# A change to a kernel

A Trainium2 kernel in Tile. Each change is traced through the code before it is run; then its result is given, and at the end why.

## The inputs

From the reference program:

~~~python
D_MODEL = 1024
BATCH = 1
SEQ = 512
DEPTH = 2
HEAD_DIM = 64
BLOCK = 128
LRU_WIDTH = D_MODEL // 2
LRU_BLOCKS = 8
LRU_BLOCK = LRU_WIDTH // LRU_BLOCKS
CONV_WIDTH = 4
LRU_C = 8.0
FOX_HEADS = (D_MODEL // 2) // HEAD_DIM
DIL_HEADS = (D_MODEL // 2) // HEAD_DIM
DIL_PATTERN = ((128, 1), (512, 4), (2048, 16))
SWA_Q_HEADS = (D_MODEL // 2) // HEAD_DIM
SWA_KV_HEADS = 2
SWA_WINDOW = 128
MEM_LEN = 256
XA_HEADS = 4
XA_HEAD_DIM = D_MODEL // XA_HEADS
D_FF = 4 * D_MODEL
ROPE_THETA = 10000.0
EPS = 1e-6
N_EVEN = (DEPTH + 1) // 2
N_ODD = DEPTH // 2
FOX_W = FOX_HEADS * HEAD_DIM
DIL_W = DIL_HEADS * HEAD_DIM
SWA_QW = SWA_Q_HEADS * HEAD_DIM
SWA_KW = SWA_KV_HEADS * HEAD_DIM
AB_IN = 2 * LRU_WIDTH + 3 * FOX_W + FOX_HEADS
AB_MIX = LRU_WIDTH + FOX_W
CD_IN = 3 * DIL_W + SWA_QW + 2 * SWA_KW
CD_MIX = DIL_W + SWA_QW
kernel_name = "hybrid_rglru_fox_dilated_swa_trunk"
_drawn_inputs = setup_inputs
def setup_inputs(seed: int = 0) -> dict:
    key = jax.random.key(seed)
    ks = iter(jax.random.split(key, 40))
    f32 = jnp.float32
    def nrm(shape, scale):
        return scale * jax.random.normal(next(ks), shape, f32)
    def gain(shape):
        return 1.0 + 0.05 * jax.random.normal(next(ks), shape, f32)
    a8 = jax.random.uniform(next(ks), (N_EVEN, LRU_WIDTH), f32, 0.9, 0.999)
    a0 = a8 ** (1.0 / LRU_C)
    lru_lambda = jnp.log(a0) - jnp.log1p(-a0)
    return {
        "x": nrm((BATCH, SEQ, D_MODEL), 1.0),
        "mem": nrm((BATCH, MEM_LEN, D_MODEL), 1.0),
        "ab_norm": gain((N_EVEN, D_MODEL)),
        "ab_w_in": nrm((N_EVEN, D_MODEL, AB_IN), D_MODEL ** -0.5),
        "ab_conv_w": nrm((N_EVEN, CONV_WIDTH, LRU_WIDTH), CONV_WIDTH ** -0.5),
        "ab_conv_b": nrm((N_EVEN, LRU_WIDTH), 0.05),
        "lru_w_a": nrm((N_EVEN, LRU_BLOCKS, LRU_BLOCK, LRU_BLOCK), LRU_BLOCK ** -0.5),
        "lru_b_a": nrm((N_EVEN, LRU_WIDTH), 0.05),
        "lru_w_i": nrm((N_EVEN, LRU_BLOCKS, LRU_BLOCK, LRU_BLOCK), LRU_BLOCK ** -0.5),
        "lru_b_i": nrm((N_EVEN, LRU_WIDTH), 0.05),
        "lru_lambda": lru_lambda,
        "fox_b_f": jax.random.uniform(next(ks), (N_EVEN, FOX_HEADS), f32, 1.0, 4.0),
        "ab_w_out": nrm((N_EVEN, AB_MIX, D_MODEL), AB_MIX ** -0.5),
        "cd_norm": gain((N_ODD, D_MODEL)),
        "cd_w_in": nrm((N_ODD, D_MODEL, CD_IN), D_MODEL ** -0.5),
        "cd_sink": nrm((N_ODD, SWA_Q_HEADS), 0.5),
        "cd_w_out": nrm((N_ODD, CD_MIX, D_MODEL), CD_MIX ** -0.5),
        "xa_norm": gain((DEPTH, D_MODEL)),
        "xa_mem_norm": gain((DEPTH, D_MODEL)),
        "xa_w_q": nrm((DEPTH, D_MODEL, D_MODEL), D_MODEL ** -0.5),
        "xa_w_kv": nrm((DEPTH, D_MODEL, 2 * D_MODEL), D_MODEL ** -0.5),
        "xa_w_o": nrm((DEPTH, D_MODEL, D_MODEL), D_MODEL ** -0.5),
        "mlp_norm": gain((DEPTH, D_MODEL)),
        "mlp_w_up": nrm((DEPTH, D_MODEL, D_FF), D_MODEL ** -0.5),
        "mlp_w_down": nrm((DEPTH, D_FF, D_MODEL), D_FF ** -0.5),
        "final_norm": gain((D_MODEL,)),
    }
def setup_inputs(seed=0):
    import zlib
    import numpy as np
    out = dict(_drawn_inputs(seed))
    spreads = {}
    factors = {'lru_b_a': 8.0,
     'lru_b_i': 8.0,
     'cd_norm': 4.137,
     'cd_sink': 37.099,
     'xa_norm': 8.0,
     'xa_mem_norm': 5.948}
    for name, (base, spread) in spreads.items():
        noise = np.random.default_rng([zlib.crc32(name.encode()), seed]).standard_normal(out[name].shape)
        drawn = base * np.exp(spread * noise) if base else spread * noise
        out[name] = __import__('jax').numpy.asarray(drawn.astype(out[name].dtype))
    for name, factor in factors.items():
        out[name] = (out[name] * factor).astype(out[name].dtype)
    return out
~~~

## The kernel

This version passes the check below. Parts that the changes do not touch are left out, as marked.

~~~python
import math
from contextlib import ExitStack
import numpy as np
import concourse.bass as bass
import concourse.tile as tile
from concourse import mybir
F32 = mybir.dt.float32
F32R = mybir.dt.float32r
BF16 = mybir.dt.bfloat16
AF = mybir.ActivationFunctionType
ALU = mybir.AluOpType
AX = mybir.AxisListType
PSUM = bass.MemoryType.PSUM
S = 512
D = 1024
MEM = 256
EPS = 1e-6
NEG = -1e30
_COLS = {}
_N = 0
for _name, _w in [
    ("ab_norm", 8), ("cd_norm", 8), ("xa_norm", 16), ("xa_mem_norm", 16), ("mlp_norm", 16),
    ("final_norm", 8), ("conv_w", 16), ("conv_b", 4), ("b_a", 4), ("b_i", 4), ("lam", 4),
    ("b_f", 8), ("sink", 8),
]:
    _COLS[_name] = _N
    _N += _w
NPAR = _N
def build(ctx, tc, a):
    nc = tc.nc
    V, A, G, T, SY = nc.vector, nc.scalar, nc.gpsimd, nc.tensor, nc.sync
    cst = ctx.enter_context(tc.tile_pool(name="cst", bufs=1))
    big = ctx.enter_context(tc.tile_pool(name="big", bufs=1))
    wp = ctx.enter_context(tc.tile_pool(name="wp", bufs=3))
    wk = ctx.enter_context(tc.tile_pool(name="wk", bufs=1))
    sm = ctx.enter_context(tc.tile_pool(name="sm", bufs=4))
    psm = ctx.enter_context(tc.tile_pool(name="psm", bufs=4, space=PSUM))
    pss = ctx.enter_context(tc.tile_pool(name="pss", bufs=2, space=PSUM))
    pst = ctx.enter_context(tc.tile_pool(name="pst", bufs=1, space=PSUM))
    BUFS = {"hgh": 8, "hgl": 8, "acth": 8, "actl": 8, "qkh": 4, "qkl": 4, "v": 4,
            "kv": 8, "pth": 4, "ptl": 4}
    cnt = [0]
    def t2k(tag, dt=F32, shape=None):
        cnt[0] += 1
        return wk.tile(shape or [128, 512], dt, tag=tag, name=f"{tag}_{cnt[0]}", bufs=BUFS[tag])
    def pair_v():
        t = t2k("v", F32R, [128, 1024])
        return t[:, :512], t[:, 512:]
    def pmm():
        cnt[0] += 1
        return psm.tile([128, 512], F32, tag="mm", name=f"mm_{cnt[0]}", bufs=3)
    def psc():
        cnt[0] += 1
        return pss.tile([128, 512], F32, tag="s", name=f"s_{cnt[0]}", bufs=2)
    def ptr():
        cnt[0] += 1
        return pst.tile([128, 512], F32, tag="t", name=f"t_{cnt[0]}", bufs=2)
    def ppv():
        cnt[0] += 1
        return pst.tile([128, 512], F32, tag="pv", name=f"pv_{cnt[0]}", bufs=1)
    def small(w, tag="sm", bufs=6, dt=F32):
        cnt[0] += 1
        return sm.tile([128, w], dt, tag=f"{tag}{w}", name=f"{tag}_{cnt[0]}", bufs=bufs)
    par = cst.tile([128, NPAR], F32, name="par")
    SY.dma_start(out=par, in_=a["par"])
    def col(name, i):
        c = _COLS[name] + i
        return par[:, c:c + 1]
    hT = big.tile([128, 8, S], F32, name="hT")
    started = []
    fraw = cst.tile([128, 8, 8], F32, name="fraw")
    first = wp.tile([128, 1024], F32, tag="wr", name="wr_first", bufs=2)
    for e in range(8):
        SY.dma_start(out=hT[:, e, :], in_=a["xT"][e * 128:(e + 1) * 128, :])
        if e == 4:
            SY.dma_start(out=fraw, in_=a["f_w"])
        if e in (0, 2):
            c = slice(e * 256, e * 256 + 512)
            SY.dma_start(out=first[:, c], in_=a["ab_w_in"][0][:, c])
    ident = cst.tile([128, 128], F32, name="ident")
    SY.dma_start(out=ident, in_=a["ident"])
    ones = cst.tile([128, 2], F32R, name="ones")
    G.memset(ones.bitcast(F32), 1.0)
    warm = small(4, tag="warm", bufs=1)
    A.activation(out=warm[:, 0:2], in_=ones.bitcast(F32), func=AF.Exp)
    ready, now = {}, [0.0]
    def step(c, f, need=(), give=()):
        return (c, f, need, give)
    def emit(s):
        c, f, need, give = s
        now[0] = max([now[0], *(ready[x] for x in need)])
        f()
        now[0] += c
        for x, late in give:
            ready[x] = now[0] + late
    def run(steps):
        for s in steps:
            emit(s)
    def merge(*lists):
        tot = [max(sum(s[0] for s in x), 1e-9) for x in lists]
        at = [0] * len(lists)
        done = [0.0] * len(lists)
        while True:
            left = [i for i in range(len(lists)) if at[i] < len(lists[i])]
            if not left:
                return
            when = {i: max([0.0, *(ready.get(x, 1e9) for x in lists[i][at[i]][2])]) for i in left}
            can = [i for i in left if when[i] <= now[0]]
            if can:
                i = min(can, key=lambda i: (done[i] + 0.5 * lists[i][at[i]][0]) / tot[i])
            else:
                i = min(left, key=lambda i: when[i])
                assert when[i] < 1e8, lists[i][at[i]][2]
            s = lists[i][at[i]]
            at[i] += 1
            done[i] += s[0]
            emit(s)
    def hi_lo(hi, lo, src, scale=None):
        if scale is None:
            A.activation(out=hi, in_=src, func=AF.Copy)
            V.tensor_tensor(out=lo, in0=src, in1=hi.bitcast(F32), op=ALU.subtract)
        else:
            A.activation(out=hi, in_=src, func=AF.Copy, scale=scale)
            V.scalar_tensor_tensor(out=lo, in0=src, scalar=scale, in1=hi.bitcast(F32),
                                   op0=ALU.mult, op1=ALU.subtract)
    def chunk(src):
        cnt[0] += 1
        i = cnt[0]
        started.append(i)
        with tc.high_priority(100 if len(started) > 4 else 0):
            raw = wp.tile([128, 1024], F32, tag="wr", name=f"wr_{i}", bufs=2)
            h = wp.tile([128, 1024], F32R, tag="wh", name=f"wh_{i}", bufs=3)
            lo = wp.tile([128, 1024], F32R, tag="wl", name=f"wl_{i}", bufs=3)
            SY.dma_start(out=raw, in_=src)
            hi_lo(h, lo, raw)
        return h, lo
    def mm3(ps, wh, wl, xh, xl, start, stop):
        T.matmul(ps, lhsT=wh, rhs=xh, start=start, stop=False)
        T.matmul(ps, lhsT=wh, rhs=xl, start=False, stop=False)
        T.matmul(ps, lhsT=wl, rhs=xh, start=False, stop=stop)
    def proj(src, xs, after, n=S, ks=range(8), need=(), give=(), bank=None):
        st = {}
        def f(k):
            def g():
                if not st:
                    st["ps"] = (bank or pmm)()[:, :n]
                    st["w"] = [c.rearrange("p (k m) -> p k m", k=8) for c in (src if type(src) is tuple else chunk(src))]
                h, lo = st["w"]
                mm3(st["ps"], h[:, k, :], lo[:, k, :], xs[k][0], xs[k][1], k == ks[0], k == ks[-1])
                if k == ks[-1]:
                    after(st["ps"])
            return g
        return [step(0.65 * n / S, f(k), need[k] if len(need) == 8 else need if k == ks[0] else (), give if k == ks[-1] else ()) for k in ks]
    def proj2(src, xs, k0, afters, need=(), banks=None):
        st = {}
        def f(e, k):
            def g():
                if "w" not in st:
                    st["w"] = [c.rearrange("p (e k m) -> p e k m", e=2, k=4) for c in chunk(src)]
                if k == 0:
                    st[e] = (banks[e] if banks else pmm)()
                h, lo = st["w"]
                x = xs[k0 + k]
                mm3(st[e], h[:, e, k, :], lo[:, e, k, :], x[0], x[1], k == 0, k == 3)
                if k == 3:
                    afters[e](st[e])
            return g
        return [step(0.65, f(e, k), need[k] if need else ()) for e in range(2) for k in range(4)]
    def proj_v(srcs, xs, out, nb, store, give=()):
        st = {}
        def f(kk, k2):
            def g():
                if not st:
                    st["ps"] = [pmm() for _ in range(min(nb, 3))] + [psc() for _ in range(nb - 3)]
                if k2 == 0:
                    st["w"] = [c.rearrange("p (k m) -> p k m", k=2) for c in chunk(srcs[kk])]
                h, lo = st["w"]
                k = 2 * kk + k2
                for b in range(nb):
                    c = slice(b * 128, (b + 1) * 128)
                    xh, xl = xs[k][0][:, c], xs[k][1][:, c]
                    T.matmul(st["ps"][b], lhsT=xh, rhs=h[:, k2, :], start=k == 0, stop=False)
                    T.matmul(st["ps"][b], lhsT=xh, rhs=lo[:, k2, :], start=False, stop=False)
                    T.matmul(st["ps"][b], lhsT=xl, rhs=h[:, k2, :], start=False, stop=k == 7)
                if k == 7:
                    for b in range(nb):
                        out.append(store(b, st["ps"][b]))
            return g
        return [step(0.65 * nb, f(kk, k2), (), give if (kk, k2) == (3, 1) else ()) for kk in range(4) for k2 in range(2)]
    def split_h(e, gname, gi):
        h, lo = t2k("hgh", F32R), t2k("hgl", F32R)
        hi_lo(h, lo, hT[:, e, :], scale=col(gname, gi))
        return h, lo
    class Stats:
        def __init__(self, nb=4, late=False):
            cnt[0] += 1
            self.late = late
            self.nb, self.n, self.i = nb, nb * 128, cnt[0]
        def square(self, out, src, eng):
            if eng is A:
                A.activation(out=out, in_=src, func=AF.Square)
            else:
                eng.tensor_tensor(out=out, in0=src, in1=src, op=ALU.mult)
        def add(self, e, src, sq=A, eng=G):
            n = self.n
            if e == 0:
                self.ssq = wk.tile([128, S], F32, tag="ssq", name=f"ssq_{self.i}", bufs=1)[:, :n]
                self.square(self.ssq, src, sq)
            else:
                q = wk.tile([128, S], F32, tag="sq", name=f"sq_{self.i}_{e}", bufs=2)[:, :n]
                self.square(q, src, sq)
                eng.tensor_tensor(out=self.ssq, in0=self.ssq, in1=q, op=ALU.add)
                if e == 7 - self.late:
                    self.a = (t2k("kv", F32R)[:, :n], t2k("kv", F32R)[:, :n])
                    hi_lo(self.a[0], self.a[1], self.ssq)
        def last(self, src, c):
            n = src.shape[1]
            x = (t2k("kv", F32R)[:, :n], t2k("kv", F32R)[:, :n])
            A.activation(out=x[0], in_=src, func=AF.Square)
            q = wk.tile([128, S], F32, tag="sq", name=f"sq_{self.i}_{c}", bufs=2)[:, :n]
            V.tensor_tensor(out=q, in0=src, in1=src, op=ALU.mult)
            V.tensor_tensor(out=x[1], in0=q, in1=x[0].bitcast(F32), op=ALU.subtract)
            return x
        def rstd(self, b0=0, nb=None, more=()):
            nb = nb or self.nb
            ps = ptr()
            parts = [(x, b0) for x in self.a] + [(x, 0) for x in more]
            for b in range(nb):
                for i, (x, o) in enumerate(parts):
                    T.matmul(ps[:, 2 * b:2 * b + 2], lhsT=x[:, (o + b) * 128:(o + b + 1) * 128], rhs=ones,
                             start=i == 0, stop=i == len(parts) - 1)
            ms = small(4)
            V.tensor_scalar(out=ms[:, :nb], in0=ps[:, :2 * nb].rearrange("p (b t) -> p b t", t=2)[:, :, 0],
                            scalar1=1.0 / D, scalar2=EPS, op0=ALU.mult, op1=ALU.add)
            self.r = small(4, tag="rstd")
            G.tensor_tensor(out=self.r[:, :nb], in0=ms[:, :nb], in1=half_neg[:, :nb], op=ALU.pow)
            return self.r
    half_neg = cst.tile([128, 4], F32, name="half_neg")
    G.memset(half_neg, -0.5)
    def spread(r, nb=4):
        ps = ptr()
        for b in range(nb):
            T.matmul(ps[:, b * 128:(b + 1) * 128], lhsT=r[:, b:b + 1].to_broadcast([128, 128]),
                     rhs=ident, start=True, stop=True)
        return ps
    Rt = cst.tile([128, S], F32, name="Rt")
    def log1p_of(out, e, w, tag):
        d = small(w, tag=tag)
        V.tensor_scalar(out=d, in0=e, scalar1=2.0, scalar2=None, op0=ALU.add)
        V.reciprocal(out=d, in_=d)
        V.tensor_tensor(out=d, in0=d, in1=e, op=ALU.mult)
        d2 = small(w, tag=tag)
        V.tensor_tensor(out=d2, in0=d, in1=d, op=ALU.mult)
        acc = small(w, tag=tag)
        V.tensor_scalar(out=acc, in0=d2, scalar1=1.0 / 17, scalar2=1.0 / 15, op0=ALU.mult, op1=ALU.add)
        for n in (13, 11, 9, 7, 5, 3, 1):
            V.tensor_tensor(out=acc, in0=acc, in1=d2, op=ALU.mult)
            V.tensor_scalar(out=acc, in0=acc, scalar1=1.0 / n, scalar2=None, op0=ALU.add)
        V.tensor_tensor(out=acc, in0=acc, in1=d, op=ALU.mult)
        V.tensor_scalar(out=out, in0=acc, scalar1=2.0, scalar2=None, op0=ALU.mult)
    def abs_of(out, z, w, tag):
        V.tensor_scalar(out=out, in0=z, scalar1=-1.0, scalar2=None, op0=ALU.mult)
        V.tensor_tensor(out=out, in0=out, in1=z, op=ALU.max)
    def soft(p, i, ps, bias, dens, sink=None):
        w = bias.shape[1]
        nm = small(1, tag="nm")
        V.tensor_tensor_reduce(out=p, in0=ps[:, :w], in1=bias, scale=-0.125,
                               scalar=3.0e38 if sink is None else sink[1],
                               op0=ALU.add, op1=ALU.min, accum_out=nm)
        A.activation(out=p, in_=p, func=AF.Exp, scale=-1.0, bias=nm, accum_out=dens[:, i:i + 1])
        if sink is not None:
            es = small(1, tag="es")
            A.activation(out=es, in_=sink[0], func=AF.Exp, bias=nm)
            V.tensor_tensor(out=dens[:, i:i + 1], in0=dens[:, i:i + 1], in1=es, op=ALU.add)
        V.reciprocal(out=dens[:, i:i + 1], in_=dens[:, i:i + 1])
        G.tensor_scalar(out=p, in0=p, scalar1=dens[:, i:i + 1], scalar2=1.0, op0=ALU.mult, op1=ALU.mult)
    def to_pt(blocks, n):
        ps = ptr()
        for src, c in blocks:
            T.transpose(ps[:, c:c + 128], src, ident)
        h, lo = t2k("pth", F32R), t2k("ptl", F32R)
        hi_lo(h[:, :n], lo[:, :n], ps[:, :n])
        return h, lo
    def v_parts(t, src, scale=None):
        g = src.shape[1] // 64
        o = t.rearrange("p (g t c) -> p g t c", g=g, t=2)
        hi_lo(o[:, :, 0, :], o[:, :, 1, :], src.rearrange("p (g c) -> p g c", g=g), scale)
    def q_parts(f):
        x = (t2k("qkh", F32R), t2k("qkl", F32R))
        for hh in range(2):
            own, other = slice(64 * hh, 64 * hh + 64), slice(64 - 64 * hh, 128 - 64 * hh)
            A.activation(out=x[hh][own, :], in_=f[own, :], func=AF.Copy)
            V.tensor_tensor(out=x[hh][other, :], in0=f[own, :], in1=x[hh][own, :].bitcast(F32), op=ALU.subtract)
        return x
    def k_parts(f):
        x = (t2k("qkh", F32R), t2k("qkl", F32R))
        lo = (t2k("acth", F32R), t2k("actl", F32R))
        for hh in range(2):
            own, other = slice(64 * hh, 64 * hh + 64), slice(64 - 64 * hh, 128 - 64 * hh)
            A.activation(out=x[hh][own, :], in_=f[own, :], func=AF.Copy)
            A.activation(out=x[hh][other, :], in_=f[own, :], func=AF.Copy)
            for r in (own, other):
                V.tensor_tensor(out=lo[hh][r, :], in0=f[own, :], in1=x[hh][own, :].bitcast(F32), op=ALU.subtract)
        return x, lo
    sums = {}
    def evac_head(y, hh, ps):
        t = t2k("kv")
        A.activation(out=t[0:64, :], in_=ps[64:128, :], func=AF.Copy)
        if hh == 0:
            sums["y"] = t2k("kv")
        o = sums["y"]
        V.tensor_tensor(out=o[64 * hh:64 * hh + 64, :], in0=ps[0:64, :], in1=t[0:64, :], op=ALU.add)
        if hh:
            hi_lo(y[0], y[1], sums.pop("y"))
    class Head:
        def __init__(self, name, hh, qk, vs, bias, y, mask_diag=None, window=False, sink=None, need_s=(),
                     need_v=(), give_s=(), give_y=()):
            self.name, self.need_s, self.need_v, self.give_s, self.give_y = name, need_s, need_v, give_s, give_y
            self.hh, self.qk, self.vs, self.bias, self.y = hh, qk, vs, bias, y
            self.mask, self.window, self.sink = mask_diag, window, sink
            self.k0 = [max(0, i - 1) if window else 0 for i in range(4)]
            self.w = [128 * (i + 1 - self.k0[i]) for i in range(4)]
            self.off = [sum(self.w[:i]) for i in range(4)]
        def score(self, i):
            if i == 3:
                cnt[0] += 1
                self.P = wk.tile([128, 1280], F32, tag="p", name=f"p_{cnt[0]}", bufs=2)
                self.den = small(4, tag="den", bufs=4)
                self.bias_of = self.bias()
            q, k = self.qk()
            w, ks = self.w[i], slice(self.k0[i] * 128, self.k0[i] * 128 + self.w[i])
            ps = psc()
            qc = slice(i * 128, (i + 1) * 128)
            hh = self.hh
            T.matmul(ps[:, :w], lhsT=q[hh][:, qc], rhs=k[0][hh][:, ks], start=True, stop=False)
# ... lines 336 to 339 left out
        def tr(self, j):
            if j == 3:
                self.pt = {}
            iq = range(j, min(4, j + 2) if self.window else 4)
            bl = []
            for i in iq:
                c = self.off[i] + (j - self.k0[i]) * 128
                bl.append((self.P[:, c:c + 128], (i - j) * 128))
            self.pt[j] = (*to_pt(bl, 128 * len(bl)), 128 * len(bl))
        def pv(self, j):
            if j == 3:
                self.po = ppv()
            h, lo, n = self.pt[j]
            v = self.vs(j)
            o = self.po[:, j * 128:j * 128 + n]
            kw = {"skip_group_check": True}
            T.matmul(o, lhsT=v, rhs=h[:, :n], start=(j == 3), stop=False, **kw)
            T.matmul(o, lhsT=v, rhs=lo[:, :n], start=False, stop=(j == 0), **kw)
            if j == 0:
                evac_head(self.y(), self.hh, self.po)
        def steps(self, prev):
            c = 2 / 2400.0
            s = [step(self.w[i] * c, lambda i=i: self.score(i), self.need_s if i == 3 else (),
                      [(("P", self.name, i), 6.5), *(self.give_s if i == 0 else ())]) for i in (3, 2, 1, 0)]
            if prev is None:
                return s
            t, p = prev.out_steps()
            return [t[0], s[0], t[1], p[0], s[1], t[2], p[1], s[2], t[3], p[2], s[3], p[3]]
        def out_steps(self):
            iq = [range(j, min(4, j + 2) if self.window else 4) for j in range(4)]
            t = [step(len(iq[j]) * 0.11, lambda j=j: self.tr(j), [("P", self.name, i) for i in iq[j]],
                      [(("T", self.name, j), 2.5)]) for j in (3, 2, 1, 0)]
            p = [step(len(iq[j]) * 128 * 2 / 2400.0, lambda j=j: self.pv(j), [("T", self.name, j), *self.need_v],
                      self.give_y if j == 0 else ()) for j in (3, 2, 1, 0)]
            return t, p
        def tail(self):
            t, p = self.out_steps()
            return [t[0], t[1], p[0], t[2], p[1], t[3], p[2], p[3]]
    def add_h(e, ps):
        V.tensor_tensor(out=hT[:, e, :], in0=hT[:, e, :], in1=ps, op=ALU.add)
    def new_h(e, gname, gi, hg, st):
        if gname is not None:
            hg.append(split_h(e, gname, gi + e))
        st.add(e, hT[:, e, :])
    def out_half(src, ys, half, then=None, need=(), late=None):
        def after(e):
            def f(ps):
                add_h(e, ps)
                if then is not None:
                    then(e)
            return f
        return [proj2(src[half * 4 + e2], ys, 4 * half, (after(2 * e2), after(2 * e2 + 1)), need,
                      (pmm, psc) if need and half * 4 + e2 == late else None) for e2 in range(4)]
    class Both:
        def __init__(self, x, y):
            self.x, self.y = x, y
        def __getitem__(self, i):
            return self.x[i] if i < 4 else self.y[i - 4]
    def out_late(src, ys, half, gname, gi, hg, st):
        def then(e):
            new_h(e, gname, gi, hg, st)
        w = out_half(src, ys, half, then, [[("y", 4 * half + k)] for k in range(4)], half * 4 + 1)
        x = [*w[0], *w[1]]
        first = [y for i, y in enumerate(x) if i % 4 < 3]
        rest = [y for i, y in enumerate(x) if i % 4 == 3]
        return first[:6], [*first[6:], *rest, *w[2], *w[3]]
    def mixer0():
        st = Stats()
        hg = []
        fw = cst.tile([128, 8, 16], F32R, name="fw")
        w0 = tuple(wp.tile([128, 1024], F32R, tag=t, name=f"{t}_first", bufs=3) for t in ("wh", "wl"))
        for e in range(8):
            hg.append(split_h(e, "ab_norm", e))
            if e in (0, 2):
                c = slice(e * 256, e * 256 + 512)
                hi_lo(w0[0][:, c], w0[1][:, c], first[:, c])
            if e == 5:
                hi_lo(fw[:, :, 0:8], fw[:, :, 8:16], fraw)
                w1 = chunk(a["ab_w_in"][1])
        sp4 = cst.tile([128, 4], F32, name="sp4")
        sp8 = cst.tile([128, 4], F32, name="sp8")
        def softplus():
# ... lines 422 to 424 left out
            el = small(4, tag="lru")
            A.activation(out=el, in_=al, func=AF.Exp, scale=-1.0)
            sp = small(4, tag="lru")
            log1p_of(sp, el, 4, "lru")
            ml = small(4, tag="lru")
            V.tensor_scalar(out=ml, in0=lam, scalar1=-1.0, scalar2=0.0, op0=ALU.mult, op1=ALU.max)
            V.tensor_tensor(out=sp, in0=sp, in1=ml, op=ALU.add)
            V.tensor_scalar(out=sp4, in0=sp, scalar1=4.0, scalar2=None, op0=ALU.mult)
            V.tensor_scalar(out=sp8, in0=sp, scalar1=-8.0, scalar2=None, op0=ALU.mult)
        psu, us, gates, rs_, is_, gs, ys = {}, {}, {}, {}, {}, {}, []
        gw = []
        def conv(b):
            u = t2k("kv")
            V.tensor_tensor(out=u, in0=psu.pop(b), in1=Rt, op=ALU.mult)
            uc = t2k("kv")
            A.activation(out=uc, in_=u, func=AF.Identity, scale=col("conv_w", 12 + b), bias=col("conv_b", b))
            for sft in (1, 2, 3):
                V.scalar_tensor_tensor(out=uc[:, sft:], in0=u[:, :S - sft], scalar=col("conv_w", (3 - sft) * 4 + b),
                                       in1=uc[:, sft:], op0=ALU.mult, op1=ALU.add)
            uh, ul = t2k("pth", F32R), t2k("ptl", F32R)
            hi_lo(uh, ul, uc)
            us[b] = (uc, uh, ul)
        def gate(b):
# ... lines 448 to 459 left out
        def gelu_in(b, ps):
            g = t2k("qkh" if b < 2 else "qkl")
            V.tensor_tensor(out=g, in0=ps, in1=Rt, op=ALU.mult)
            gs[b] = g
        def recur():
# ... lines 465 to 467 left out
            for b in range(4):
                th, r = t2k("kv"), rs_[b]
                A.activation(out=th, in_=r, func=AF.Tanh, scale=sp4[:, b:b + 1])
                A.activation(out=r, in_=r, func=AF.Exp, scale=sp8[:, b:b + 1])
                V.scalar_tensor_tensor(out=th, in0=r, scalar=1.0, in1=th, op0=ALU.add, op1=ALU.mult)
                V.tensor_scalar(out=r, in0=th, scalar1=-1.0, scalar2=1.0, op0=ALU.mult, op1=ALU.add)
                V.scalar_tensor_tensor(out=th, in0=r, scalar=1.0, in1=th, op0=ALU.add, op1=ALU.mult)
                mv.append(th)
            for b in range(4):
                A.activation(out=mv[b], in_=mv[b], func=AF.Sqrt)
            for b in range(4):
                V.tensor_tensor(out=mv[b], in0=mv[b], in1=is_[b], op=ALU.mult)
                V.tensor_tensor_scan(out=mv[b], data0=rs_[b], data1=mv[b], initial=0.0, op0=ALU.mult, op1=ALU.add)
                V.tensor_tensor(out=mv[b], in0=mv[b], in1=gs[b], op=ALU.mult)
                y = (t2k("acth", F32R), t2k("actl", F32R))
                hi_lo(y[0], y[1], mv[b])
                ys.append(y)
        def stash(b):
            def f(ps):
                psu[b] = ps
            return f
        def u_proj(b, bank=None):
            return proj(a["ab_w_in"][b], hg, stash(b), bank=bank)
        fx = {}
        def f_proj():
            ps = pmm()
            for k in range(8):
                T.matmul(ps[:16, :], lhsT=fw[:, k, :], rhs=hg[k][0], start=(k == 0), stop=False)
                T.matmul(ps[:16, :], lhsT=fw[:, k, :], rhs=hg[k][1], start=False, stop=(k == 7))
            fx["t"] = t2k("kv")
            A.activation(out=fx["t"][:16, :], in_=ps[:16, :], func=AF.Copy)
        def f_log():
            with tc.high_priority(400):
                f_log_()
        def f_log_():
# ... lines 503 to 505 left out
            f2 = small(64, tag="f2", bufs=1)
            A.activation(out=f2, in_=ps[:, :64], func=AF.Copy)
            z = small(32, tag="f", bufs=6)
            f3 = f2.rearrange("p (b t h) -> p b t h", b=4, t=2)
            z3 = z.rearrange("p (b h) -> p b h", b=4)
            V.tensor_tensor(out=z3, in0=f3[:, :, 0, :], in1=f3[:, :, 1, :], op=ALU.add)
            V.tensor_tensor(out=z3, in0=z3, in1=st.r.rearrange("p (b o) -> p b o", o=1).to_broadcast([128, 4, 8]),
                            op=ALU.mult)
            bf = par[:, _COLS["b_f"]:_COLS["b_f"] + 8].rearrange("p (o h) -> p o h", o=1).to_broadcast([128, 4, 8])
            V.tensor_tensor(out=z3, in0=z3, in1=bf, op=ALU.add)
            az = small(32, tag="f", bufs=6)
            abs_of(az, z, 32, "f")
            A.activation(out=az, in_=az, func=AF.Exp, scale=-1.0)
            lf = small(32, tag="f", bufs=6)
            log1p_of(lf, az, 32, "f")
            V.scalar_tensor_tensor(out=lf, in0=z, scalar=0.0, in1=lf, op0=ALU.min, op1=ALU.subtract)
            fx["lf"] = tuple(small(32, tag=f"lf{i}", bufs=1, dt=F32R) for i in range(2))
            hi_lo(*fx["lf"], lf)
        ch = cst.tile([128, S], F32R, tag="chdm", name="ch")
        G.memset(ch.bitcast(F32), 0.0)
        self_ = cst.tile([128, 8], F32, name="self")
        sel = cst.tile([128, 8], F32R, name="sel")
        identb = cst.tile([128, 128], BF16, name="identb")
        cmask = cst.tile([128, 128], BF16, name="cmask")
        def consts():
            trif, tri_ = (wk.tile([128, 1280], t, tag="p", name=f"tri_{t}", bufs=2) for t in (F32, F32R))
            SY.dma_start(out=trif[:, :S], in_=a["tri"])
            V.tensor_copy(tri_[:, :S], trif[:, :S])
            fx["tri"] = tri_
            SY.dma_start(out=self_, in_=a["sel"])
            V.tensor_copy(sel, self_)
            V.tensor_copy(identb, ident)
            cmf = t2k("kv")[:, :128]
            SY.dma_start(out=cmf, in_=a["cmask"])
            V.tensor_copy(cmask, cmf)
        def f_sum():
            ps = pmm()
            for b in range(4):
                for i, part in enumerate(fx["lf"]):
                    T.matmul(ps[:8, b * 128:], lhsT=part[:, b * 8:(b + 1) * 8], rhs=fx["tri"][:, :S - b * 128],
                             start=(b == 0 and i == 0), stop=(b == 3 and i == 1))
            A.activation(out=ch[0:8, :], in_=ps[:8, :], func=AF.Copy, scale=-8.0)
            V.scalar_tensor_tensor(out=ch[32:40, :], in0=ps[:8, :], scalar=-8.0, in1=ch[0:8, :].bitcast(F32),
                                   op0=ALU.mult, op1=ALU.subtract)
        def bias(head):
            def f():
                ps = psc()
                T.matmul(ps, lhsT=sel[:, head:head + 1].to_broadcast([128, 128]), rhs=ch, start=True, stop=True)
                B = t2k("kv")
                A.activation(out=B, in_=ps, func=AF.Copy)
                return lambda i: B[:, :128 * (i + 1)]
            return f
        qks = {}
        def qk_proj(p):
            def after(c):
                def f(ps):
                    t = t2k("kv")
                    V.tensor_tensor(out=t, in0=ps, in1=Rt, op=ALU.mult)
                    qks.setdefault(p, []).append(k_parts(t) if c else q_parts(t))
                return f
            need = [("S", p - 2)] if p >= 2 else ()
            return [*proj(a["ab_w_in"][8 + p], hg, after(0), need=need, give=[(("q", p), 3.0)]),
                    *proj(a["ab_w_in"][12 + p], hg, after(1), give=[(("k", p), 3.0)])]
# ... lines 569 to 571 left out
        for e in range(8):
            st.add(e, hT[:, e, :], sq=G, eng=V)
        run(proj(w1, hg, stash(1)))
        run(u_proj(2))
# ... lines 576 to 578 left out
        run(u_proj(3, psc))
        A.activation(out=Rt, in_=spread(st.r), func=AF.Copy)
        conv(0)
        conv(1)
# ... lines 583 to 594 left out
        def store(b, ps):
            t = t2k("v", F32R, [128, 1024])
            v_parts(t, ps, st.r[:, b:b + 1])
            return t
# ... lines 599 to 602 left out
        def y_of(p):
            def f():
                while len(yb) <= p:
                    yb.append((t2k("acth", F32R), t2k("actl", F32R)))
                return yb[p]
            return f
# ... lines 609 to 614 left out
    Rm = cst.tile([128, MEM], F32, name="Rm")
    def mem_tiles():
        for e in range(8):
            if e % 2 == 0:
                m = t2k("kv")
                SY.dma_start(out=m.rearrange("p (k s) -> p k s", k=2),
                             in_=a["memT"][e * 128:(e + 2) * 128, :].rearrange("(k p) s -> p k s", p=128))
            yield e, m[:, (e % 2) * MEM:(e % 2 + 1) * MEM]
    ms = Stats(nb=2)
    mems = mem_tiles()
    def mem_stats(e0, e1):
        def f():
            for e, m in mems:
                ms.add(e, m)
                if e == e1 - 1:
                    return
        return step(0.0, f)
    def mem_spread():
        A.activation(out=Rm, in_=spread(ms.r, nb=2)[:, :MEM], func=AF.Copy)
    def mem_parts(li):
        out = []
        for e, m in mem_tiles():
            if e % 2 == 0:
                h, lo = pair_v()
            c = slice((e % 2) * MEM, (e % 2 + 1) * MEM)
            V.scalar_tensor_tensor(out=m, in0=m, scalar=col("xa_mem_norm", li * 8 + e), in1=Rm,
                                   op0=ALU.mult, op1=ALU.mult)
            hi_lo(h[:, c], lo[:, c], m)
            out.append((h[:, c], lo[:, c]))
        return out
    def cross(li, hg, st, mp):
        vv, ks, qs, sc, os_ = {0: [], 1: []}, {}, {}, {}, []
        def v_proj(hp):
            def store(b, ps):
                tags = ("kv", "kv") if hp == 0 else ("pth", "ptl")
                o = (t2k(tags[0], F32R), t2k(tags[1], F32R))
                hi_lo(o[0], o[1], ps)
                return o
            return proj_v(a["xa_v"][(li * 2 + hp) * 4:(li * 2 + hp) * 4 + 4], mp, vv[hp], 2, store,
                          give=[(("xv", hp), 2.5)])
        def k_proj(h):
            def after(d):
                def f(ps):
                    if d == 0:
                        ks[h] = (t2k("kv", F32R), t2k("kv", F32R))
                    hi_lo(ks[h][0][:, d * MEM:(d + 1) * MEM], ks[h][1][:, d * MEM:(d + 1) * MEM], ps)
                return f
            return [x for d in range(2) for x in proj(a["xa_k"][li * 8 + 2 * h + d], mp, after(d), n=MEM,
                                                      give=[(("xk", h, d), 2.0)])]
        def q_proj(h, after_h=None):
            need = () if after_h is None else [("xP", after_h, 1)]
            def after(ps):
                q = (t2k("qkh", F32R), t2k("qkl", F32R))
                hi_lo(q[0], q[1], ps)
                qs.setdefault(h, []).append(q)
            return [x for d in range(2) for x in proj(a["xa_q"][li * 8 + 2 * h + d], hg, after, need=need,
                                                      give=[(("xq", h, d), 2.0)])]
        def scale():
            st.rstd()
            sc["p"], sc["n"] = small(4, tag="r16"), small(4, tag="r16")
            V.tensor_scalar(out=sc["p"], in0=st.r, scalar1=1.0 / 16, scalar2=None, op0=ALU.mult)
            V.tensor_scalar(out=sc["n"], in0=st.r, scalar1=-1.0 / 16, scalar2=None, op0=ALU.mult)
        Ps, PTs = {}, {}
        def score(h, i2):
            def f():
                if i2 == 0:
                    cnt[0] += 1
                    Ps[h] = wk.tile([128, 1280], F32, tag="p", name=f"p_{cnt[0]}", bufs=2)
# ... lines 683 to 694 left out
                for i in (2 * i2, 2 * i2 + 1):
                    c = slice((i % 2) * MEM, (i % 2 + 1) * MEM)
                    A.activation(out=Ps[h][:, i * MEM:(i + 1) * MEM], in_=ps[:, c], func=AF.Exp,
                                 scale=sc["p"][:, i:i + 1], bias=mx[:, i % 2:i % 2 + 1],
                                 accum_out=den[:, i % 2:i % 2 + 1])
                V.reciprocal(out=den, in_=den)
# ... lines 701 to 704 left out
        def tr(h, m):
            def f():
                PTs[h, m] = to_pt([(Ps[h][:, i * MEM + m * 128:i * MEM + (m + 1) * 128], i * 128)
                                   for i in range(4)], 512)
            return f
        def pv(h, d):
            def f():
                po = ppv()
                vc = slice((h % 2) * 256 + d * 128, (h % 2) * 256 + (d + 1) * 128)
                for m in range(2):
                    v = vv[h // 2][m]
                    mm3(po, v[0][:, vc], v[1][:, vc], PTs[h, m][0], PTs[h, m][1], m == 0, m == 1)
                o = (t2k("acth", F32R), t2k("actl", F32R))
                hi_lo(o[0], o[1], po)
                os_.append(o)
            return f
        def sc_steps(h):
            need = [(x, h, d) for x in ("xk", "xq") for d in range(2)]
            return [step(1.28, score(h, i), need, [(("xP", h, i), 4.0)]) for i in range(2)]
        def out_steps(h):
            return [*(step(0.45, tr(h, m), [("xP", h, 0), ("xP", h, 1)], [(("xT", h, m), 2.0)]) for m in range(2)),
                    *(step(1.28, pv(h, d), [("xT", h, 0), ("xT", h, 1), ("xv", h // 2)], [(("xo", h, d), 2.0)])
                      for d in range(2))]
        ready.clear()
        run(q_proj(0))
        scale()
        run(q_proj(1))
        run(k_proj(0))
# ... lines 733 to 742 left out
    def mlp(li, hg, st0, gname, gi, st):
        nhg = []
        end = gname is None
        def after_up(qd, f, hid):
            def fn(ps):
# ... lines 748 to 754 left out
                if end and qd == 3:
                    t = t2k("kv")
                    V.tensor_tensor(out=t, in0=r, in1=Rt, op=ALU.mult)
                    V.tensor_tensor(out=r, in0=r, in1=t, op=ALU.mult)
                    A.activation(out=h, in_=r, func=AF.Copy)
                else:
                    A.activation(out=h, in_=r, func=AF.Square)
# ... lines 762 to 765 left out
        def after_down(qd, e):
            def fn(ps):
                if end and qd == 3:
                    add_h(e, ps)
                    st.add(e, hT[:, e, :])
                    A.activation(out=hT[:, e, :], in_=hT[:, e, :], func=AF.Copy, scale=col("final_norm", e))
                    return
                t = t2k("kv")
                V.tensor_tensor(out=t, in0=ps, in1=Rt, op=ALU.mult)
                V.tensor_tensor(out=hT[:, e, :], in0=hT[:, e, :], in1=t, op=ALU.add)
                if qd == 3:
                    new_h(e, gname, gi, nhg, st)
            return fn
        for qd in range(4):
            hid = []
            for f in range(8):
# ... lines 782 to 784 left out
                if qd == 0 and f == 2:
                    r2 = small(4, tag="r2")
                    V.tensor_tensor(out=r2, in0=st0.r, in1=st0.r, op=ALU.mult)
                    A.activation(out=Rt, in_=spread(r2), func=AF.Copy)
            for e in range(7 if end and qd == 3 else 8):
                run(proj(a["mlp_down"][(li * 4 + qd) * 8 + e], hid, after_down(qd, e)))
# ... lines 791 to 793 left out
    def finish(src, hid, st):
        w = chunk(src)
        out = a["out"].rearrange("(e p) s -> p e s", p=128)
        for i in range(2):
            c = slice(i * 256, (i + 1) * 256)
            x = [(h[:, c], lo[:, c]) for h, lo in hid]
            def after(ps, c=c, i=i):
                h7 = hT[:, 7, c]
                V.tensor_tensor(out=h7, in0=h7, in1=ps, op=ALU.add)
                st.rstd(2 * i, 2, st.last(h7, i))
                A.activation(out=h7, in_=h7, func=AF.Copy, scale=col("final_norm", 7))
                A.activation(out=Rt[:, c], in_=spread(st.r, nb=2)[:, :256], func=AF.Copy)
            run(proj(w, x, after, n=256))
        for i in range(2):
            c = slice(i * 256, (i + 1) * 256)
            for e in range(8):
                (G if e in (2, 5) else V).tensor_tensor(out=hT[:, e, c], in0=hT[:, e, c], in1=Rt[:, c], op=ALU.mult)
                if e % 2:
                    (SY if e % 4 == 1 else A).dma_start(out=out[:, e - 1:e + 1, c], in_=hT[:, e - 1:e + 1, c])
    def mixer1(hg, st):
        ready.clear()
        cosR = cst.tile([128, S], F32, name="cosR")
        SY.dma_start(out=cosR, in_=a["cos"])
        sinR = cst.tile([128, S], F32, name="sinR")
        SY.dma_start(out=sinR, in_=a["sin"])
        dm = cst.tile([128, S], F32, tag="chdm", name="dm")
        SY.dma_start(out=dm, in_=a["dmask"])
        sw = cst.tile([128, 256], F32, name="sw")
        SY.dma_start(out=sw, in_=a["smask"])
        nsink = small(8, tag="sink", bufs=1)
        V.tensor_scalar(out=nsink, in0=par[:, _COLS["sink"]:_COLS["sink"] + 8], scalar1=-1.0, scalar2=None,
                        op0=ALU.mult)
        def tables():
            st.rstd()
            A.activation(out=Rt, in_=spread(st.r), func=AF.Copy)
            V.tensor_tensor(out=cosR, in0=cosR, in1=Rt, op=ALU.mult)
            V.tensor_tensor(out=sinR, in0=sinR, in1=Rt, op=ALU.mult)
        qk, raws = {}, {}
        def rope_raw(name):
            def f(ps):
                raw = t2k("kv")
                A.activation(out=raw, in_=ps, func=AF.Copy)
                swp = t2k("kv")
                for b in range(4):
                    o = b ^ 1
                    SY.dma_start(out=swp[b * 32:(b + 1) * 32, :], in_=raw[o * 32:(o + 1) * 32, :])
                raws[name] = (raw, swp)
            return f
        def rope_fin(name):
            raw, swp = raws.pop(name)
            V.tensor_tensor(out=raw, in0=raw, in1=cosR, op=ALU.mult)
            V.tensor_tensor(out=swp, in0=swp, in1=sinR, op=ALU.mult)
            V.tensor_tensor(out=raw, in0=raw, in1=swp, op=ALU.add)
            qk[name] = k_parts(raw) if name[0] == "k" else q_parts(raw)
        def rope(c, name, need=()):
            fins.append(step(0.0, lambda: rope_fin(name), [("raw", name)], [(("qk", name), 3.0)]))
            return proj(a["cd_w_in"][c], hg, rope_raw(name), need=need, give=[(("raw", name), 5.0)])
        fins = []
        vd, vc = [], {}
        def v_proj(c, dst):
            st = {}
            def after(ps):
                st["t"] = t2k("kv")
                V.tensor_tensor(out=st["t"], in0=ps, in1=Rt, op=ALU.mult)
            def tok():
                ps = ptr()
                for b in range(4):
                    T.transpose(ps[:, b * 128:(b + 1) * 128], st["t"][:, b * 128:(b + 1) * 128], ident)
                if c == 13:
                    for i in range(2):
                        dst.append(wk.tile([128, S], F32R, tag="sq", name=f"vd_{i}", bufs=2))
                        v_parts(dst[-1], ps[:, i * 256:(i + 1) * 256])
                else:
                    dst.append(t2k("v", F32R, [128, 1024]))
                    v_parts(dst[0], ps)
            fins.append(step(0.45, tok, [("raw", c)], [(("v", c), 2.5)]))
            return proj(a["cd_w_in"][c], hg, after, give=[(("raw", c), 2.0)])
        ys = {}
        def y_of(p):
            def f():
                if p not in ys:
                    ys[p] = (t2k("acth", F32R), t2k("actl", F32R))
                return ys[p]
            return f
# ... lines 878 to 901 left out
        def q(p, *need):
            return rope(p, f"q{p}", [("S", x) for x in need])
        def k(p, *need):
            return rope(4 + p, f"k{p}", [("S", x) for x in need])
        def v(p):
            return v_proj(14 + p, vc[p])
        def d(p, *need):
            return rope(8 + p, f"d{p}", [("S", x) for x in need])
# ... lines 910 to 942 left out
        def after_o(e):
            def f(ps):
                add_h(e, ps)
                new_h(e, "mlp_norm", li * 8, hg2, st)
            return f
# ... lines 948 to 956 left out
def _by_col(w):
    n = w.shape[1]
    return w.reshape(8, 128, n // 128, 128).transpose(2, 1, 0, 3).reshape(n // 128, 128, 1024)
def _by_row(w):
    return w.reshape(4, 2, 128, 512).transpose(0, 2, 1, 3).reshape(4, 128, 1024)
def _by_half(w):
    return w.reshape(2, 4, 128, 4, 2, 128).transpose(0, 3, 2, 4, 1, 5).reshape(8, 128, 1024)
def _cols(v):
    return np.asarray(v).reshape(-1, 128).T
# ... lines 966 to 988 left out
def kernel(**x):
# ... lines 990 to 1004 left out
    def put(name, v):
        par[:, _COLS[name]:_COLS[name] + v.shape[1]] = v
# ... lines 1007 to 1041 left out
    for k, v in arrays.items():
        aps[k[3:]] = nc.dram_tensor(k, v.shape, mybir.dt.from_np(v.dtype), kind="ExternalInput").ap()
    aps["out"] = nc.dram_tensor("out_0", (D, S), F32, kind="ExternalOutput").ap()
# ... lines 1045 to 1049 left out
~~~

## The check

Each version is built for the chip and then run in the instruction-level simulator with its race detector on. The run must end, and the outputs must be finite and agree with the reference within bounds. A version can fail by a data race, a semaphore race, a deadlock, NaN or inf, wrong values, a read of memory that it has not written, or a refusal by the build. The simulator fills memory that was never written with NaN and refuses most reads of bytes that still belong to an earlier tile. Tile gives a tile its slot at its first write; tiles of one tag take their slots in the order in which the code first writes them, while other ready work may be reordered; a deadlock over slots is found when the kernel is built.

## Change 1, to the kernel above

~~~diff
--- before.py
+++ after.py
@@ -128,11 +128,13 @@
         i = cnt[0]
         started.append(i)
         with tc.high_priority(100 if len(started) > 4 else 0):
-            raw = wp.tile([128, 1024], F32, tag="wr", name=f"wr_{i}", bufs=2)
             h = wp.tile([128, 1024], F32R, tag="wh", name=f"wh_{i}", bufs=3)
-            lo = wp.tile([128, 1024], F32R, tag="wl", name=f"wl_{i}", bufs=3)
-            SY.dma_start(out=raw, in_=src)
-            hi_lo(h, lo, raw)
+            lo = wp.tile([128, 1024], F32R, tag="wl", name=f"wl_{i}", bufs=4)
+            SY.dma_start(out=lo.bitcast(F32), in_=src)
+            A.activation(out=h, in_=lo.bitcast(F32), func=AF.Copy)
+            nh = wp.tile([128, 1024], F32, tag='wr', name=f'wn_{i}', bufs=1)
+            A.activation(out=nh, in_=h.bitcast(F32), func=AF.Copy, scale=-1.0)
+            G.dma_start(out=lo.bitcast(F32), in_=nh, accum_op=ALU.add)
         return h, lo
     def mm3(ps, wh, wl, xh, xl, start, stop):
         T.matmul(ps, lhsT=wh, rhs=xh, start=start, stop=False)
~~~

### Trace

1. The single hunk is in `chunk`.
   - The `raw` tile (tag `wr`, bufs=2) goes.
   - `lo` (tag `wl`) goes from bufs=3 to bufs=4 and receives the weight by `SY.dma_start(out=lo.bitcast(F32), in_=src)`.
   - `h` is an ACT copy of `lo`.
   - A new `nh` (tag `wr`, F32, bufs=1, 4096 bytes per partition) holds -h.
   - `G.dma_start(..., accum_op=ALU.add)` adds `nh` into `lo`. The call to `hi_lo` goes. No PSUM is touched.

2. Arithmetic. With raw weight w, `lo` = w, `h` = round(w), `nh` = -h, and finally `lo` = w - h. The old `V.tensor_tensor(... op=ALU.subtract)` gave the same difference, written through an F32R output. The remainder is small and holds only the low bits of w, so the values stay close. No wrong-value fault follows from the formula.

3. Can the accumulate meet another access of `lo`? The Trainium skill's DMA page warns that an accumulate reads its destination and writes it later, so every earlier access must have completed. Here the order is load, ACT read of `lo`, ACT write of `nh`, accumulate, then the matmuls. All name the tiles `lo`, `h` and `nh`; the tracked dependencies put a completion wait at each link, and the bitcast is a view of the same tile. Each chunk issues one accumulate, and each element is named once. This race closes.

4. Is the accumulate legal for its queue? That DMA page ties accumulate to GpSimd, and the call is on `G`. Source and destination are both F32 after the bitcast, so no cast arises. Shapes are [128, 1024] on both sides. Legal.

5. Do slots cycle? `wr_first` is last read by the `hi_lo(w0...)` at e=2; `w1 = chunk(...)` comes at e=5, so the first `nh` can take a slot. A middle chunk's `nh` waits for the previous accumulate, which waits only on its own load and ACT copies. The next load waits on matmuls of an older chunk. For the last chunk, in `finish`, the waits also point backward. No cycle appears, even with one `wr` slot.

6. Tag counts. The unchanged lines still say `name="wr_first", bufs=2`, and `w0` still takes `wl` with bufs=3. So `wr` is asked for as 2 and then 1, and `wl` as 3 and then 4. Among the printed lines of the passing kernel each tag keeps one count (`p` 2, `sq` 2, `f` 6). One tag shares one set of slots, so the two requests conflict.

7. What does that cost in bytes? Per partition:
   - cst, printed tiles: about 12704.
   - big: 16384.
   - wp before: (2+3+3)*4096 = 32768.
   - wk: tags in `BUFS` 131072, `ssq` 2048, `sq` 4096, `p` 10240, together 147456.
   - sm, printed tags at 32-byte padding: about 2816.

   The sum is 212128, against about 208 KiB = 212992. Omitted tiles in `score` add to it. If the swap to wr=1, wl=4 held, growth would be 0. If the first counts held, it would also be 0. If the larger count of each tag held, wp would be 36864 and the total 216224, over the limit. Only that last reading overflows, and the code does not settle which holds.

8. Is `lo` still a proper F32R operand? `mm3` passes `wl` as F32R `lhsT`. Its last writer is now a DMA through an F32 view, which does not round to F32R. Elsewhere, loaded constants are staged: `V.tensor_copy(sel, self_)` and `V.tensor_copy(tri_[:, :S], trif[:, :S])` pass DMA data through a converting engine write before an F32R matmul, even for constants such as `sel`. `fw` goes through `hi_lo`. Only `ones` reaches an F32R matmul from an F32 view alone, by a constant memset. So in the printed lines no DMA-written bytes feed an F32R matmul directly; the change makes every projection do so. The Trainium skill does not say whether that is refused.

9. Neighbours. The added Pool DMA sits among the `G` adds and multiplies; its wait on `nh` can delay them but closes no loop. The parts of `gate`, `score` and `kernel` left out are not relied on.

10. Weighing. Ordering, slots and arithmetic close. Two build-time exposures remain: conflicting slot counts on tags `wr` and `wl` with under 1 KiB of printed space free, and an F32R matmul operand last written unrounded by DMA. Either would be met before anything runs, so a build refusal is the likeliest failure, though not certain.

Verdict before the run: the build refuses it (chance of passing: 41 in 100).

### Result

The version was refused by the build.

~~~text
AssertionError: In a pool, same tags must have the same bufs, align_bytes and offset, but bufs 4 != 3 or align_bytes 32 != 32 or offset None != None for wl
  line 1048, in kernel: build(ctx, tc, aps)
  line 925, in build: heads, ya, yb, qk_proj = mixer0()
  line 420, in mixer0: w1 = chunk(a["ab_w_in"][1])
  line 132, in chunk: lo = wp.tile([128, 1024], F32R, tag="wl", name=f"wl_{i}", bufs=4)
~~~

## Trying a fix

Step 6 found this fault. For `wl`, the message's 4 is the request in `chunk`, and its 3 comes from `w0`, written earlier in `mixer0`. The same slip waits on `wr`: 2 for `wr_first`, 1 for `nh`. The repair gives both older requests the new counts.

~~~diff
--- before.py
+++ after.py
@@ -70,5 +70,5 @@
     started = []
     fraw = cst.tile([128, 8, 8], F32, name="fraw")
-    first = wp.tile([128, 1024], F32, tag="wr", name="wr_first", bufs=2)
+    first = wp.tile([128, 1024], F32, tag="wr", name="wr_first", bufs=1)
     for e in range(8):
         SY.dma_start(out=hT[:, e, :], in_=a["xT"][e * 128:(e + 1) * 128, :])
@@ -410,5 +410,5 @@
         hg = []
         fw = cst.tile([128, 8, 16], F32R, name="fw")
-        w0 = tuple(wp.tile([128, 1024], F32R, tag=t, name=f"{t}_first", bufs=3) for t in ("wh", "wl"))
+        w0 = tuple(wp.tile([128, 1024], F32R, tag=t, name=f"{t}_first", bufs=n) for t, n in (("wh", 3), ("wl", 4)))
         for e in range(8):
             hg.append(split_h(e, "ab_norm", e))
~~~

Every printed request now agrees: `wr` 1, `wh` 3, `wl` 4. Eight slots of 4096 bytes keep `wp` at 32768 per partition. The first `nh` waits for `wr_first`, whose reads come earlier in code order, so no loop is expected. The main remaining risk is an F32R matmul operand last written through an F32 view by an accumulating DMA, which the first refusal could have hidden. Chance of passing: 66 in 100.

The patched version was refused by the build.

~~~text
DOES NOT COMPILE: [INTERNAL_ERROR] [NCC_INLA001] Unhandled exception with message: === BIR verification failed ===
Reason: Instruction output is consumed by FP32r matmult I-235 but is not rounded to FP32r
Instruction: I-140
Opcode: DMACopy
Instruction Source: (DMACopy: I-140)Source Kernel "kernel:"File "kernel.py",line 133
Output index: 0
Argument AP:
Access Pattern: [[1024,128],[1,1024]]
Offset: 0
Memory Location: {wl_16_139}@SB<0,74272>(128x4096)#Internal DebugInfo: <wl_16_139||[128, 1024]>
[cut]
~~~

### A second try, on top of the first

The count fault is gone; the fault of step 8, which it hid, now shows. I-140 is the `DMACopy` from line 133, the load into `lo.bitcast(F32)`; its destination is `wl_16_139`, read by FP32r matmul I-235. The accumulate writes the same operand through the same view, so moving only the load would leave an unrounded writer. The printed message is cut after this instruction. This repair lets both DMAs write a plain F32 tile and gives `lo` only F32R engine writes. Separate tiles for the weight and -h beside the present seven `wh` and `wl` slots would need a ninth slot. Here `raw` takes the `wr` slot, `lo` carries -h until the accumulate has read it, then receives the rounded remainder. Eight slots remain.

~~~diff
--- before.py
+++ after.py
@@ -131,9 +131,10 @@
             h = wp.tile([128, 1024], F32R, tag="wh", name=f"wh_{i}", bufs=3)
             lo = wp.tile([128, 1024], F32R, tag="wl", name=f"wl_{i}", bufs=4)
-            SY.dma_start(out=lo.bitcast(F32), in_=src)
-            A.activation(out=h, in_=lo.bitcast(F32), func=AF.Copy)
-            nh = wp.tile([128, 1024], F32, tag='wr', name=f'wn_{i}', bufs=1)
-            A.activation(out=nh, in_=h.bitcast(F32), func=AF.Copy, scale=-1.0)
-            G.dma_start(out=lo.bitcast(F32), in_=nh, accum_op=ALU.add)
+            raw = wp.tile([128, 1024], F32, tag="wr", name=f"wr_{i}", bufs=1)
+            SY.dma_start(out=raw, in_=src)
+            A.activation(out=h, in_=raw, func=AF.Copy)
+            A.activation(out=lo, in_=h.bitcast(F32), func=AF.Copy, scale=-1.0)
+            G.dma_start(out=raw, in_=lo.bitcast(F32), accum_op=ALU.add)
+            A.activation(out=lo, in_=raw, func=AF.Copy)
         return h, lo
     def mm3(ps, wh, wl, xh, xl, start, stop):
~~~

Both writes of `lo` are now ACT outputs in F32R, as in `hi_lo`, and neither DMA writes a matmul operand. The negated `h` is already rounded, so the remainder should match the old subtraction. `wp` stays at 32768 bytes per partition. The last copy waits for the accumulate, and the next load for that copy; these waits point backward. The remaining risk is the accumulating DMA itself. Chance of passing: 80 in 100.

The patched version passed the check.

The run confirms the two repairs together; neither `wr` count was tested alone, and nothing was run on a chip. The patch cures the fault for the check and keeps the accumulating DMA. It gives up loading straight into `lo`, and the single `raw` slot holds back the next load. Asking for `wr` 2 and `wl` 3 in `chunk` was another place for the count repair. "as in `hi_lo`" is wrong for `lo`: there `V` writes it.

## Why change 1 failed

Two rules decide the case, and both come from the build's messages: one tag in one pool keeps one `bufs`, and a DMA load from a kernel input into a tile that an FP32r matmul reads is refused when its output is not rounded to FP32r. The constant memsets of `ones` and `ch` through an F32 view stand in the passing version, so the build does not refuse every write through such a view.

Before the change, `chunk` asked for `wr`, `wh` and `wl` with the counts of `wr_first` and `w0`. Its load went to the F32 tile `raw`, and `hi_lo` wrote both matmul operands through F32R outputs. The bitcast in the change gave the DMA an F32 output instead.

On a chip. The build refuses this version, so no program exists and nothing reaches a chip.

The trace in hindsight. Steps 6 and 8 decided it: step 6 found the first refusal, and the second confirmed the doubt of step 8.

In step 8, "Only `ones` reaches an F32R matmul from an F32 view alone" holds of whole tiles but is false of bytes: rows 8 to 31 and 40 to 127 of `ch` are written only by `G.memset(ch.bitcast(F32), 0.0)` in the printed lines, and `bias` uses `rhs=ch`. Its "the change makes every projection do so" is too wide as well: `f_proj` takes its weights from `fw`, which `mixer0` still fills with `hi_lo` and not through `chunk`.

The totals of step 7 recount correctly (212128 and 216224), but none of its three readings of which count holds applies: the second request is refused.

The patched version keeps the `wp` slots at eight and gives `lo` ACT outputs in F32R.

To carry over. When a change alters `bufs` on a tagged tile, find every other `tile` call with that tag in the same pool, tiles made under an f-string or loop tag included, and check that the counts are equal. When it alters who writes an F32R matmul operand, check that every engine write of it, apart from such a constant memset, and every DMA load of it from a kernel input has an F32R output; a load through an F32 view does not.
